# A change to a kernel

A Trainium2 kernel in Tile for eight cores. Each change is traced through the code before it is run; then its result is given, and at the end why.

## The inputs

From the reference program:

~~~python
D_MODEL = 1024
BATCH = 1
SEQ = 512
DEPTH = 2
EPS = 1e-6
HEAD_DIM = 64
MIX_WIDTH = D_MODEL
N_GROUPS = 4
GROUP_WIDTH = MIX_WIDTH // N_GROUPS
POOL_WINDOWS = (2, 4, 8, 16)
POOL_GROUP = GROUP_WIDTH // len(POOL_WINDOWS)
SWA_Q_HEADS = GROUP_WIDTH // HEAD_DIM
SWA_KV_HEADS = 2
SWA_GQA = SWA_Q_HEADS // SWA_KV_HEADS
SWA_WINDOW = 128
SWA_BLOCK = SWA_WINDOW
CONV_WIDTH = 3
DIFF_HEADS = GROUP_WIDTH // HEAD_DIM
DIFF_QK_DIM = HEAD_DIM // 2
DIFF_V_DIM = HEAD_DIM
Q_BLOCK = 128
SPLITS = (GROUP_WIDTH,
          SWA_Q_HEADS * HEAD_DIM, SWA_KV_HEADS * HEAD_DIM, SWA_KV_HEADS * HEAD_DIM,
          GROUP_WIDTH, GROUP_WIDTH, GROUP_WIDTH,
          DIFF_HEADS * 2 * DIFF_QK_DIM, DIFF_HEADS * 2 * DIFF_QK_DIM, DIFF_HEADS * DIFF_V_DIM)
IN_PROJ_WIDTH = sum(SPLITS)
PEER_HEADS = 8
PEER_KEYS = 128
PEER_EXPERTS = PEER_KEYS * PEER_KEYS
PEER_QUERY_DIM = 256
PEER_HALF = PEER_QUERY_DIM // 2
PEER_TOPK = 16
PEER_TOKEN_BLOCK = 128
_drawn_inputs = setup_float32
def setup_float32(seed: int = 0) -> dict:
    key = jax.random.key(0)
    ks = jax.random.split(key, 24)
    nrm = lambda k, shape, scale: jax.random.normal(k, shape, jnp.float32) * scale
    gain = lambda k, shape: 1.0 + 0.02 * jax.random.normal(k, shape, jnp.float32)
    L = DEPTH
    return {
        "x": nrm(ks[0], (BATCH, SEQ, D_MODEL), 1.0),
        "norm1_g": gain(ks[1], (L, D_MODEL)),
        "w_in": nrm(ks[2], (L, D_MODEL, IN_PROJ_WIDTH), D_MODEL ** -0.5),
        "w_pool": nrm(ks[3], (L, len(POOL_WINDOWS), POOL_GROUP, POOL_GROUP), POOL_GROUP ** -0.5),
        "swa_q_norm": gain(ks[4], (L, HEAD_DIM)),
        "swa_k_norm": gain(ks[5], (L, HEAD_DIM)),
        "swa_sinks": nrm(ks[6], (L, SWA_Q_HEADS), 1.0),
        "conv_w": nrm(ks[7], (L, CONV_WIDTH, GROUP_WIDTH), CONV_WIDTH ** -0.5),
        "diff_q_norm": gain(ks[8], (L, DIFF_QK_DIM)),
        "diff_k_norm": gain(ks[9], (L, DIFF_QK_DIM)),
        "lam_q1": nrm(ks[10], (L, DIFF_QK_DIM), 0.1),
        "lam_k1": nrm(ks[11], (L, DIFF_QK_DIM), 0.1),
        "lam_q2": nrm(ks[12], (L, DIFF_QK_DIM), 0.1),
        "lam_k2": nrm(ks[13], (L, DIFF_QK_DIM), 0.1),
        "out_norm_g": gain(ks[14], (L, MIX_WIDTH)),
        "w_out": nrm(ks[15], (L, MIX_WIDTH, D_MODEL), MIX_WIDTH ** -0.5),
        "norm2_g": gain(ks[16], (L, D_MODEL)),
        "w_query": nrm(ks[17], (L, D_MODEL, PEER_HEADS * PEER_QUERY_DIM), D_MODEL ** -0.5),
        "sub_keys": nrm(ks[18], (L, 2, PEER_KEYS, PEER_HALF), PEER_HALF ** -0.5),
        "peer_u": nrm(ks[19], (L, PEER_EXPERTS, D_MODEL), D_MODEL ** -0.5),
        "peer_v": nrm(ks[20], (L, PEER_EXPERTS, D_MODEL), PEER_HEADS ** -0.5),
    }
def setup_float32(seed=0):
    import zlib
    import numpy as np
    out = dict(_drawn_inputs(seed))
    spreads = {}
    factors = {'swa_q_norm': 2.946,
     'swa_k_norm': 2.768,
     'swa_sinks': 8.0,
     'diff_q_norm': 2.854,
     'diff_k_norm': 2.723}
    for name, (base, spread) in spreads.items():
        noise = np.random.default_rng([zlib.crc32(name.encode()), seed]).standard_normal(out[name].shape)
        drawn = base * np.exp(spread * noise) if base else spread * noise
        out[name] = __import__('jax').numpy.asarray(drawn.astype(out[name].dtype))
    for name, factor in factors.items():
        out[name] = (out[name] * factor).astype(out[name].dtype)
    return out
def setup_inputs():
    return {k: jnp.asarray(v).astype(jnp.bfloat16) for k, v in setup_float32(0).items()}
~~~

## The kernel

This version passes the check below. Parts that the changes do not touch are left out, as marked.

~~~python
import math
import numpy as np
import concourse.bass as bass
from concourse import mybir
BF = mybir.dt.bfloat16
F32 = mybir.dt.float32
HF = mybir.dt.float16
U32 = mybir.dt.uint32
OP = mybir.AluOpType
AF = mybir.ActivationFunctionType
AX = mybir.AxisListType
RG = [list(range(8))]
ALL = ("core_a", "core_b", "hbm")
EPS = 1e-6
NEG = -1.0e30
def input_shard_spec():
    return {
        "x": (None, ALL, None),
        "w_query": (None, None, ALL),
        "peer_u": (None, ALL, None),
        "peer_v": (None, ALL, None),
    }
# ... lines 23 to 57 left out
        bs = np.where((dist >= 0) & (dist < 128), -sb * dist, NEG)
        b0 = np.where(j >= 128, bs, NEG)
# ... lines 60 to 69 left out
        per.append(np.concatenate([bs, b0, kd, own, prev], axis=1))
        first.append(own0)
    return shared_arr.astype(np.float32), offs, np.stack(per).astype(np.float32), np.stack(first).astype(np.float16)
CELLS = ((0, 1, 16), (1, 1, 8), (2, 2, 5), (4, 4, 3), (8, 8, 1))
POFF = {"bs": (0, 256), "b0": (256, 256), "kd": (512, 512), "own": (1024, 128), "prev": (1152, 128)}
def kernel(tc, ins, outs):
    nc = tc.nc
    V, S, PE = nc.vector, nc.scalar, nc.tensor
# ... lines 78 to 93 left out
    with tc.tile_pool(name="cst", bufs=1) as cst, \
            tc.tile_pool(name="wk", bufs=1) as wk, \
            tc.tile_pool(name="big", bufs=1) as big, \
            tc.tile_pool(name="psa", bufs=4, space=bass.MemoryType.PSUM) as psa, \
            tc.tile_pool(name="psb", bufs=2, space=bass.MemoryType.PSUM) as psb, \
            tc.manual_schedule():
        def P1(shape, dt=F32):
            return psa.tile(shape, dt, name="p1", tag="p1")
        def P2(shape, dt=F32):
            return psb.tile(shape, dt, name="p2", tag="p2")
        def W(shape, dt, name, bufs=1, tag=None):
            return wk.tile(shape, dt, name=name, tag=tag or name, bufs=bufs)
        def load(out_, in_, eng=None, after=None):
            d = (eng or nc.sync).dma_start(out=out_, in_=in_)
            if after is not None:
                tc.add_manual_dep(d.ins, after.ins.name, mybir.DependencyInfo(mybir.DependencyClass.Sync, mybir.DependencyReason.DATA), reason="paced load")
            return d
        x_nat = wk.tile([64, 1024], BF, name="x_nat", tag="rsnd", bufs=2)
        load(x_nat[:], ins["x"][0])
        sh = cst.tile([128, sh_np.shape[1]], BF, name="sh")
        load(sh[:], sh_d[:])
        def C(k):
            o, n = OFFS[k]
            return sh[:, o:o + n]
        ident = C("ident")
        epsc = cst.tile([128, 1], F32, name="epsc")
        V.memset(epsc[:], EPS)
        g1s, g2s = [], []
        small = [dict(), dict()]
        def load_gain(name, l):
            t = cst.tile([128, 8], BF, name="%s%d_b" % (name, l))
            load(t[:], ins[name][l].rearrange("(c p) -> p c", p=128), S if name == "norm1_g" and l == 0 else None)
            return t
        g1 = [load_gain("norm1_g", 0), None]
        def wi_loads(l):
            t = W([128, 8, 640], BF, "wi")
            src = ins["w_in"][l]
            def sl(j, off):
                return lambda after=None: load(t[:, :, j * 64:j * 64 + 64], src[:, bass.ds(off, 64)].rearrange("(c p) f -> p c f", p=128), after=after)
            return t, [sl(2, kv * 64 + 512), sl(3, uu * 64 + 1792), sl(0, uu * 64 + 256), sl(1, uu * 64 + 1536),
                       sl(7, uu * 64), sl(8, kv * 64 + 640), sl(9, uu * 64 + 2048),
                       sl(4, uu * 64 + 768), sl(5, uu * 64 + 1280), sl(6, uu * 64 + 1024)]
        wi, wl = wi_loads(0)
        for f in wl[:4]:
            f()
        def PC(k):
            o, n = POFF[k]
            return per[:, o:o + n]
        def small_loads(l, eng=None):
            d = {}
            nm = lambda s: "%s%d" % (s, l)
            gq = cst.tile([128, 2], BF, name=nm("gq"))
            V.memset(gq[:], 0.0)
            load(gq[0:64, 0:1], ins["swa_q_norm"][l].unsqueeze(1), eng)
            load(gq[64:96, 0:1], ins["diff_q_norm"][l].unsqueeze(1))
            load(gq[96:128, 0:1], ins["diff_q_norm"][l].unsqueeze(1), eng)
            load(gq[0:64, 1:2], ins["swa_k_norm"][l].unsqueeze(1))
            load(gq[64:96, 1:2], ins["diff_k_norm"][l].unsqueeze(1), eng)
            load(gq[96:128, 1:2], ins["diff_k_norm"][l].unsqueeze(1))
            d["gq"] = gq
            snb = cst.tile([128, 1], BF, name=nm("snb"))
            load(snb[:], ins["swa_sinks"][l][bass.ds(uu, 1)].unsqueeze(0).broadcast_to([128, 1]))
            d["snb"] = snb
            lamv = cst.tile([128, 4, 32], BF, name=nm("lamv"))
            for j, n in enumerate(("lam_q1", "lam_k1", "lam_q2", "lam_k2")):
                load(lamv[:, j, :], ins[n][l].unsqueeze(0).broadcast_to([128, 32]), eng if j % 2 else None)
            d["lamv"] = lamv
            cwb = cst.tile([64, 3], BF, name=nm("cwb"))
            load(cwb[:], ins["conv_w"][l][:, bass.ds(uu * 64, 64)].rearrange("k c -> c k"))
            d["cwb"] = cwb
            wp = cst.tile([64, 64], BF, name=nm("wp"))
            load(wp[:], ins["w_pool"][l][bass.ds(uu, 1)].rearrange("o c d -> c (o d)"))
            d["wp"] = wp
            gyb = cst.tile([128, 2], BF, name=nm("gyb"))
            og = ins["out_norm_g"][l]
            for m in range(4):
                load(gyb[(m % 2) * 64:(m % 2) * 64 + 64, m // 2:m // 2 + 1], og[bass.ds(uu * 64 + m * 256, 64)].unsqueeze(1))
            d["gyb"] = gyb
            skn = cst.tile([128, 2, 128], BF, name=nm("skn"))
            load(skn[:], ins["sub_keys"][l].rearrange("c k h -> k c h"))
            d["skn"] = skn
            return d
        def small_a(l, d):
            nm = lambda s: "%s%d" % (s, l)
            gq = d["gq"]
            g4 = cst.tile([128, 4], F32, name=nm("g4"))
            V.memset(g4[:], 0.0)
            V.tensor_scalar(g4[0:64, 0:1], gq[0:64, 0:1], 64.0 ** -0.5, None, OP.mult)
            V.tensor_scalar(g4[64:96, 1:2], gq[64:96, 0:1], 32.0 ** -0.5, None, OP.mult)
            V.tensor_scalar(g4[96:128, 2:3], gq[96:128, 0:1], 32.0 ** -0.5, None, OP.mult)
            V.tensor_copy(g4[:, 3:4], gq[:, 1:2])
            d["g4"] = g4
            sn = cst.tile([128, 1], F32, name=nm("sn"))
            V.tensor_copy(sn[:], d["snb"][:])
            d["sn"] = sn
        def small_b(l, d):
            nm = lambda s: "%s%d" % (s, l)
            lamv = d["lamv"]
            pr = cst.tile([128, 2, 32], F32, name=nm("lampr"))
            V.tensor_tensor(pr[:], lamv[:, 0::2, :], lamv[:, 1::2, :], OP.mult)
            ls = cst.tile([128, 4], F32, name=nm("lams"))
            V.tensor_reduce(ls[:, 0:2], pr[:], AX.X, OP.add)
            S.activation(ls[:, 2:4], ls[:, 0:2], AF.Exp)
            li = 0.8 - 0.6 * math.exp(-0.3 * l)
            nl = cst.tile([128, 1], F32, name=nm("nlam"))
            V.tensor_tensor(nl[:], ls[:, 3:4], ls[:, 2:3], OP.subtract)
            V.tensor_scalar(nl[:], nl[:], -li, None, OP.add)
            d["nlam"] = nl
            cw = cst.tile([64, 3], F32, name=nm("cw"))
            V.tensor_copy(cw[:], d["cwb"][:])
            dg = cst.tile([64, 3, 64], BF, name=nm("dgw"))
            for k in range(3):
                V.tensor_scalar(dg[:, k, :], ident[0:64, 0:64], cw[:, k:k + 1], None, OP.mult)
            d["dgw"] = dg
        def small_c(l, d):
            nm = lambda s: "%s%d" % (s, l)
            li = 0.8 - 0.6 * math.exp(-0.3 * l)
            gy = cst.tile([128, 2], F32, name=nm("gy"))
            V.tensor_copy(gy[:], d["gyb"][:])
            V.tensor_scalar(gy[64:128, 1:2], d["gyb"][64:128, 1:2], 1.0 - li, None, OP.mult)
            d["gy"] = gy
            ps = P1([128, 2, 128], BF)
            for c in range(2):
                PE.transpose(ps[:, c, :], d["skn"][:, c, :], ident)
            skT = cst.tile([128, 2, 128], BF, name=nm("skT"))
            V.tensor_copy(skT[:], ps[:])
            d["skT"] = skT
        def W2K(name):
            return big.tile([128, 1024], BF, name=name, tag="w2k", bufs=34)
        def wo_loads(l):
            ts, fs = [], []
            for u in range(4):
                for j in range(2):
                    t = W2K("wo")
                    ts.append(t)
                    for h in range(2):
                        r = j * 512 + h * 256 + u * 64
                        fs.append(lambda after=None, t=t, h=h, r=r: load(t[h * 64:h * 64 + 64, :], ins["w_out"][l, r:r + 64, :], after=after))
            return ts, fs
        def load_wq(l, after=None):
            t = W([128, 8, 256], BF, "wq")
            load(t[:], ins["w_query"][l].rearrange("(c p) f -> p c f", p=128), after=after)
            return t
        def load_u(l, k, after=None):
            t = W2K("un")
            load(t[:], ins["peer_u"][l, k * 128:(k + 1) * 128, :], after=after)
            return t
        def load_v(l, k, after=None):
            t = W2K("vt")
            load(t[:], ins["peer_v"][l, k * 128:(k + 1) * 128, :], after=after)
            return t
        def transpose_u(un, k):
            ps = P1([128, 8, 128], BF)
            for c in range(8):
                PE.transpose(ps[:, c, :], un[:, c * 128:(c + 1) * 128], ident)
            t = big.tile([128, 8, 128], BF, name="ut", tag="w2k", bufs=34)
            if k % 2:
                V.tensor_copy(t[:], ps[:])
            else:
                S.copy(t[:], ps[:])
            return t
        def coll(out_, in_, sem_kw=None, **kw):
            with tc.collective(replica_groups=RG, shared_outs=[out_], sems=1) as cc:
                (r,) = cc.sems
                inc = cc.remote_dma_broadcast_einops(out_, in_, remote_sem=r, **kw)
                cc.wait_inc(r, inc, acquire=[out_])
        def rsqrt(dst, src):
            S.activation(dst, src, AF.Ln, bias=epsc[:, 0:1])
            S.activation(dst, dst, AF.Exp, scale=-0.5)
        def warm(n):
            ps = P1([128, 512])
            for _ in range(n):
                PE.matmul(ps[:], lhsT=ident, rhs=sh[:, 0:512], start=True, stop=True)
        def norm_T(x32, g, xa, t0, n):
            sq = W([128, 8, n], BF, "sqn%d" % n)
            S.activation(sq[:], x32[:, :, t0:t0 + n], AF.Square)
            ms = P1([128, n])
            for c in range(8):
                PE.matmul(ms[:], lhsT=C("ones"), rhs=sq[:, c, :], start=(c == 0), stop=(c == 7))
            xg = W([128, 8, n], F32, "xg", bufs=2, tag="rs")
            V.tensor_tensor(xg[:], x32[:, :, t0:t0 + n], g[:].unsqueeze(2).broadcast_to([128, 8, n]), OP.mult)
            rs = W([128, n], F32, "rsn%d" % n)
            rsqrt(rs[:], ms[:])
            xn = W([128, 8, n], HF, "xn%d" % n)
            last = V.tensor_tensor(xn[:], xg[:], rs[:].unsqueeze(1).broadcast_to([128, 8, n]), OP.mult)
            coll(xa[:].rearrange("p c (r t) -> p c r t", r=8)[:, :, :, t0:t0 + n], xn[:], repeat="R p c t -> S p c R t")
            return last
        def new_xa():
            return W([128, 8, 512], HF, "xa")
        xps = P1([128, 8, 64], BF)
        for c in range(8):
            PE.transpose(xps[:, c, :], x_nat[:, c * 128:(c + 1) * 128], ident[0:64, 0:64])
        S.preload_act_table_set("natural_log_exp_and_others")
        x32 = W([128, 8, 64], F32, "x32", bufs=2)
# ... lines 288 to 294 left out
        per = cst.tile([128, per_np.shape[2]], BF, name="per")
        load(per[:], per_d[bass.ds(uu, 1)].rearrange("o p f -> p (o f)"))
        own0 = cst.tile([128, 128], HF, name="own0")
        load(own0[:], first_d[bass.ds(uu, 1)].rearrange("o p f -> p (o f)"))
        sm = small_loads(0, S)
        uns = [load_u(0, k) for k in range(10)]
        wo, wl = wo_loads(0)
        for f in wl:
# ... lines 303 to 307 left out
        tkt = cst.tile([128, 182], U32, name="tkt")
        load(tkt[:], tk_d[:])
        iot = cst.tile([128, 128, 16], BF, name="iot")
        load(iot[:].rearrange("p a b -> p (a b)"), io_d[:])
        zt = cst.tile([128, 16], BF, name="zt")
        V.memset(zt[:], 0.0)
        for l in range(2):
            uts = {}
            def turn(*ks):
                for k in ks:
                    uts[k] = transpose_u(uns[k], k)
            small_a(l, sm)
            if l == 1:
                turn(0, 1, 2)
                small_b(l, sm)
                small_c(l, sm)
                turn(3, 4, 5, 6)
            def proj(c0, m):
                ps = P1([m, 512])
                for c in range(8):
                    last = PE.matmul(ps[:], lhsT=wi[:, c, c0:c0 + m], rhs=xa[:, c, :], start=(c == 0), stop=(c == 7))
                return ps, last
            def sqr(ps):
                sq = W([128, 512], BF, "sq2", bufs=2)
                S.activation(sq[:], ps, AF.Square)
                return sq
            def stat(sq, blk):
                ms = P1([128, 512])
                PE.matmul(ms[:], lhsT=C(blk), rhs=sq[:], start=True, stop=True)
                rs = W([128, 512], F32, "rs", bufs=2)
                rsqrt(rs[:], ms[:])
                return rs
            vt = W([128, 4, 192], HF, "vtok")
            def vproj(n):
                ps = P1([128, 192])
                for c in range(8):
                    PE.matmul(ps[:], lhsT=xa[:, c, n * 128:(n + 1) * 128], rhs=wi[:, c, 448:640], start=(c == 0), stop=(c == 7))
                (V.tensor_copy if n == 0 else S.copy)(vt[:, n, :], ps[:])
            kps, ki = proj(128, 128)
            if l == 1:
                uns += [load_u(1, k, ki) for k in range(10, 16)]
            ksq = sqr(kps[:])
            qps, _ = proj(0, 128)
            qsq = sqr(qps[:])
            krs = stat(ksq, "blkq")
            vproj(0)
            qrs = stat(qsq, "blkq")
            kn = W([128, 512], HF, "kn")
            V.scalar_tensor_tensor(kn[:], kps[:], sm["g4"][:, 3:4], krs[:], OP.mult, OP.mult)
            qn = []
            for j in range(3):
                t = W([128, 512], HF, "qn%d" % j)
                V.scalar_tensor_tensor(t[:], qps[:], sm["g4"][:, j:j + 1], qrs[:], OP.mult, OP.mult)
                qn.append(t)
            vproj(1)
            sps = P2([128, 4, 256])
            for n in range(4):
                PE.matmul(sps[:, n, :], lhsT=ident, rhs=PC("b0" if n == 0 else "bs"), start=True, stop=False)
                k0 = 0 if n == 0 else (n - 1) * 128
                PE.matmul(sps[:, n, 128 if n == 0 else 0:256], lhsT=qn[0][:, n * 128:(n + 1) * 128], rhs=kn[:, k0:(n + 1) * 128], start=False, stop=True)
            mx = W([128, 4], F32, "mx")
            V.tensor_reduce(mx[:], sps[:], AX.X, OP.max)
            nm = W([128, 4], F32, "nm")
            V.tensor_scalar(nm[:], mx[:], sm["sn"][:, 0:1], -1.0, OP.max, OP.mult)
            pb = W([128, 4, 256], HF, "pb", tag="ob")
            se = W([128, 4], F32, "se")
            es = W([128, 4], F32, "es")
            S.activation(es[:], nm[:], AF.Exp, bias=sm["sn"][:, 0:1])
            for n in range(4):
                S.activation(pb[:, n, :], sps[:, n, :], AF.Exp, bias=nm[:, n:n + 1], accum_out=se[:, n:n + 1])
            dws = [None] * 4
            def diff_scores(n):
                nk = (n + 1) * 128
                dps = P1([128, 2, 256]) if n < 2 else P2([128, 2, 512])
                for m in range(2):
                    PE.matmul(dps[:, m, 0:nk], lhsT=C("sel2"), rhs=PC("kd")[:, 0:nk], start=True, stop=False)
                    PE.matmul(dps[:, m, nk - 128:nk], lhsT=ident, rhs=C("tri"), start=False, stop=False)
                    PE.matmul(dps[:, m, 0:nk], lhsT=qn[1 + m][:, n * 128:(n + 1) * 128], rhs=kn[:, 0:nk], start=False, stop=True)
                dm = W([128, 2], F32, "dm", bufs=4)
                V.tensor_reduce(dm[:], dps[:, :, 0:nk], AX.X, OP.max, negate=True)
                pd = W([128, 2, 512], HF, "pd", bufs=4, tag="wr")
                sd = W([128, 2], F32, "sd", bufs=4)
                for m in range(2):
                    S.activation(pd[:, m, 0:nk], dps[:, m, 0:nk], AF.Exp, bias=dm[:, m:m + 1], accum_out=sd[:, m:m + 1])
                dws[n] = (pd, sd)
            def diff_diag(n):
                pd, sd = dws[n]
                rd = W([128, 2], F32, "rd", bufs=4)
                V.reciprocal(rd[:], sd[:])
                V.tensor_tensor(rd[:, 1:2], rd[:, 1:2], sm["nlam"][:], OP.mult)
                dd = W([128, 2, 128], HF, "dd", bufs=4)
                for m in range(2):
                    V.tensor_scalar(dd[:, m, :], ident, rd[:, m:m + 1], None, OP.mult)
                dws[n] = (pd, dd)
            diff_scores(0)
            diff_scores(1)
            diff_scores(3)
            vproj(2)
            vproj(3)
            if l == 0:
                small_b(l, sm)
            hc, _ = proj(256, 128)
            cs = W([64, 512], F32, "cs", bufs=2, tag="ai")
            S.copy(cs[:], hc[64:128, :])
            zc = W([64, 514], HF, "zc")
            bps, _ = proj(384, 64)
            bs = W([64, 512], F32, "bsb", bufs=2, tag="ai")
            S.copy(bs[:], bps[:])
            V.tensor_tensor(es[:], es[:], se[:], OP.add)
            V.reciprocal(es[:], es[:])
            db = W([128, 4, 128], HF, "db")
            for n in range(4):
                V.tensor_scalar(db[:, n, :], ident, es[:, n:n + 1], None, OP.mult)
            diff_scores(2)
            V.memset(zc[:, 0:2], 0.0)
            V.tensor_tensor(zc[:, 2:514], hc[0:64, :], cs[:], OP.mult)
            dps2 = P1([64, 512])
            for n in range(4):
                PE.matmul(dps2[:, n * 128:(n + 1) * 128], lhsT=vt[:, n, 0:64], rhs=own0[:] if n == 0 else PC("own"), start=True, stop=(n == 0))
                if n:
                    PE.matmul(dps2[:, n * 128:(n + 1) * 128], lhsT=vt[:, n - 1, 0:64], rhs=PC("prev"), start=False, stop=True)
            dpl = W([64, 512], HF, "dpl")
            S.copy(dpl[:], dps2[:])
            wtb = W([128, 4, 2, 128], HF, "wtb", tag="ws")
            tps = P2([128, 4, 2, 128])
            for n in range(4):
                for j in range(2):
                    PE.matmul(tps[:, n, j, :], lhsT=pb[:, n, j * 128:(j + 1) * 128], rhs=db[:, n, :], start=True, stop=True)
            diff_diag(0)
            diff_diag(1)
            V.tensor_copy(wtb[:, 0:2], tps[:, 0:2])
            S.copy(wtb[:, 2:4], tps[:, 2:4])
            diff_diag(3)
            diff_diag(2)
            y0 = P1([128, 512])
            PE.matmul(y0[0:64, :], lhsT=sm["wp"][:], rhs=dpl[:], start=True, stop=True)
            y1 = P1([128, 512])
            for k in range(3):
                PE.matmul(y1[0:64, :], lhsT=sm["dgw"][:, k, :], rhs=zc[:, k:k + 512], start=(k == 0), stop=(k == 2))
            wds = {}
            def diff_tr(n):
                pd, dd = dws[n]
                tp = P1([128, 4, 128])
                for kb in range(n + 1):
                    for m in range(2):
                        PE.matmul(tp[:, kb, :], lhsT=pd[:, m, kb * 128:(kb + 1) * 128], rhs=dd[:, m, :], start=(m == 0), stop=(m == 1))
                wd = W([128, 4, 128], HF, "wd", bufs=2)
                (V.tensor_copy if n % 2 else S.copy)(wd[:, 0:n + 1, :], tp[:, 0:n + 1, :])
                wds[n] = wd
            def diff_pv(n):
                for kb in range(n + 1):
                    PE.matmul(y1[64:128, n * 128:(n + 1) * 128], lhsT=vt[:, kb, 128:192], rhs=wds[n][:, kb, :], start=(kb == 0), stop=(kb == n))
            ysb = W([128, 2, 512], F32, "ysb", tag="oa")
            yn = W([128, 8, 2, 64], HF, "yn", bufs=2, tag="rr")
            def ystat(j, c0, c1):
                sq = W([128, 512], BF, "sq2", bufs=2)
                S.activation(sq[:, c0:c1], ysb[:, j, c0:c1], AF.Square)
                ms = P1([128, 512])
                PE.matmul(ms[:, c0:c1], lhsT=C("blk6"), rhs=sq[:, c0:c1], start=True, stop=True)
                rs = W([128, 512], F32, "rs", bufs=2)
                rsqrt(rs[:, c0:c1], ms[:, c0:c1])
                V.scalar_tensor_tensor(yn[:, c0 // 64:c1 // 64, j, :], ysb[:, j, c0:c1].rearrange("p (s t) -> p s t", t=64), sm["gy"][:, j:j + 1],
                                       rs[:, c0:c1].rearrange("p (s t) -> p s t", t=64), OP.mult, OP.mult)
            diff_tr(0)
            diff_tr(1)
            for n in range(4):
                js = (1,) if n == 0 else (0, 1)
                for j in js:
                    PE.matmul(y0[64:128, n * 128:(n + 1) * 128], lhsT=vt[:, n - 1 + j, 64:128], rhs=wtb[:, n, j, :], start=(j == js[0]), stop=(j == 1))
            if l == 0:
                small_c(l, sm)
            V.tensor_copy(ysb[:, 0, :], y0[:])
            diff_pv(0)
            diff_pv(1)
            diff_tr(3)
            V.tensor_tensor(ysb[0:64, 1, :], y1[0:64, :], bs[:], OP.mult)
            diff_tr(2)
            V.tensor_copy(ysb[64:128, 1, 0:256], y1[64:128, 0:256])
            ystat(0, 0, 512)
            diff_pv(3)
            diff_pv(2)
            V.tensor_copy(ysb[64:128, 1, 256:512], y1[64:128, 256:512])
            ystat(1, 0, 256)
            ystat(1, 256, 512)
            yr = W([128, 8, 128], HF, "yr", bufs=2, tag="rr")
            coll(yr[:], yn[:].rearrange("p s j t -> p s (j t)"), rearrange="R p S f -> S p R f")
            turn(*((0, 1, 2, 3) if l == 0 else (7, 8, 9, 10)))
            ops = P1([128, 8, 64])
            for c in range(8):
                for u in range(4):
                    for j in range(2):
                        PE.matmul(ops[:, c, :], lhsT=wo[u * 2 + j][:, c * 128:(c + 1) * 128], rhs=yr[:, 2 * u, j * 64:(j + 1) * 64],
                                  start=(u == 0 and j == 0), stop=(u == 3 and j == 1))
            xm = W([128, 8, 64], F32, "xm")
            V.tensor_tensor(xm[:], ops[:], x32[:], OP.add)
            xa = new_xa()
            norm_T(xm, g2[l], xa, 0, 64)
            turn(*(range(4, 12) if l == 0 else range(11, 16)))
            if l == 0:
                warm(2)
            else:
                xmh = W([128, 8, 64], BF, "xmh", tag="qn0")
                V.tensor_copy(xmh[:], xm[:])
                xml = W([128, 8, 64], BF, "xml", tag="qn1")
                V.tensor_tensor(xml[:], xm[:], xmh[:], OP.subtract)
                xrp = P2([128, 8, 128])
                for c in range(8):
                    PE.matmul(xrp[0:64, c, :], lhsT=xmh[:, c, :], rhs=ident, start=True, stop=True)
                for c in range(8):
                    PE.matmul(xrp[64:128, c, :], lhsT=xml[:, c, :], rhs=ident, start=True, stop=True)
                xr = W([128, 1024], BF, "xr", tag="rs", bufs=2)
                V.tensor_copy(xr[:], xrp[:].rearrange("p c d -> p (c d)"))
                warm(2)
            S.preload_act_table(AF.Gelu)
            qT = W([128, 2, 4, 8, 16], HF, "qT")
            for c2 in range(2):
                ps = P1([128, 512])
                for c in range(8):
                    PE.matmul(ps[:], lhsT=wq[:, c, c2 * 128:(c2 + 1) * 128], rhs=xa[:, c, :], start=(c == 0), stop=(c == 7))
                (S.copy if c2 == 0 else V.tensor_copy)(qT[:, c2].rearrange("p i r t -> p r i t"), ps[:].rearrange("p (r i t) -> p r i t", r=8, i=4))
            gl = W([128, 16, 8, 4, 16], BF, "gl")
            vts = []
            if l == 0:
                wi, wl = wi_loads(1)
            def hidden(k):
                ps = P1([128, 512])
                for c in range(8):
                    last = PE.matmul(ps[:], lhsT=uts[k][:, c, :], rhs=xa[:, c, :], start=(c == 0), stop=(c == 7))
                vts.append(load_v(l, k, last))
                if l == 0 and k < 10:
                    wl[k](last)
                S.activation(gl[:, k].rearrange("p r i t -> p (r i t)"), ps[:], AF.Gelu)
            hidden(0)
            sk = P2([128, 4, 2, 128])
            for i in range(4):
                for c2 in range(2):
                    PE.matmul(sk[:, i, c2, :], lhsT=qT[:, c2, i].rearrange("p r t -> p (r t)"), rhs=sm["skT"][:, c2, :], start=True, stop=True)
            ske = W([128, 8, 128], F32, "ske", tag="oa")
            v16 = W([128, 2, 4, 16], F32, "v16")
            tmp = W([128, 128], F32, "tkt1", bufs=2)
            for i in range(4):
                V.scalar_tensor_tensor(ske[:, 2 * i:2 * i + 2].bitcast(U32), sk[:, i].bitcast(U32), 0xFFFFFF80,
                                       tkt[:, 0:128].unsqueeze(1).broadcast_to([128, 2, 128]), OP.bitwise_and, OP.bitwise_or)
                for c2 in range(2):
                    src = ske[:, 2 * i + c2, :]
                    V.max(v16[:, c2, i, 0:8], src)
                    tmp = W([128, 128], F32, "tkt1", bufs=2)
                    V.match_replace(tmp[:], v16[:, c2, i, 0:8], src, -3.0e38)
                    V.max(v16[:, c2, i, 8:16], tmp[:])
            for k in range(1, 6):
                hidden(k)
                if l == 0 and k < 5:
                    turn(11 + k)
            ixi = W([128, 2, 4, 16], U32, "ixi")
            V.tensor_scalar(ixi[:], v16[:].bitcast(U32), 127, None, OP.bitwise_and)
            ixf = W([128, 8, 16], BF, "ixf")
            V.tensor_copy(ixf[:], ixi[:].rearrange("p c g k -> p (c g) k"))
            ixw = W([128, 8, 16, 16], BF, "ixw", bufs=2, tag="ai")
            S.copy(ixw[:], ixf[:].unsqueeze(3).broadcast_to([128, 8, 16, 16]))
            cd = W([128, 4, 54], F32, "cd")
            o = 0
            for a0, na, nb_ in CELLS:
                V.tensor_tensor(cd[:, :, o:o + na * nb_].rearrange("p g (a b) -> p g a b", a=na),
                                v16[:, 0, :, a0:a0 + na].unsqueeze(3).broadcast_to([128, 4, na, nb_]),
                                v16[:, 1, :, 0:nb_].unsqueeze(2).broadcast_to([128, 4, na, nb_]), OP.add)
                o += na * nb_
            V.scalar_tensor_tensor(cd[:].bitcast(U32), cd[:].bitcast(U32), 0xFFFFFF00,
                                   tkt[:, 128:182].unsqueeze(1).broadcast_to([128, 4, 54]), OP.bitwise_and, OP.bitwise_or)
            bv = W([128, 4, 16], F32, "bv")
            for i in range(4):
                V.max(bv[:, i, 0:8], cd[:, i, :])
                tmp = W([128, 54], F32, "tkt2", bufs=2)
                V.match_replace(tmp[:], bv[:, i, 0:8], cd[:, i, :], -3.0e38)
                V.max(bv[:, i, 8:16], tmp[:])
            ab = W([128, 2, 4, 16], U32, "ab")
            V.tensor_scalar(ab[:, 0], bv[:].bitcast(U32), 4, 15, OP.logical_shift_right, OP.bitwise_and)
# ... lines 584 to 589 left out
            S.activation(th[:], yv[:], AF.Tanh, scale=0.5)
            eq = W([128, 8, 16, 16], BF, "eq", bufs=2, tag="ai")
            V.tensor_tensor(eq[:], C("iot16").rearrange("p (x k) -> p x k", x=16).unsqueeze(1).broadcast_to([128, 8, 16, 16]),
                            abf[:].unsqueeze(2).broadcast_to([128, 8, 16, 16]), OP.is_equal)
            V.tensor_tensor(eq[:], eq[:], ixw[:], OP.mult)
# ... lines 595 to 620 left out
            def onehots(i):
                oa = W([128, 128, 16], BF, "oa")
                ob = W([128, 128, 16], BF, "ob")
                V.tensor_tensor(oa[:], iot[:], sl[:, 0, i].unsqueeze(1).broadcast_to([128, 128, 16]), OP.is_equal)
                V.tensor_tensor(ob[:], iot[:], sl[:, 1, i].unsqueeze(1).broadcast_to([128, 128, 16]), OP.is_equal)
                V.tensor_tensor(ob[:], ob[:], sl[:, 2, i].unsqueeze(1).broadcast_to([128, 128, 16]), OP.mult)
                oab[i] = (oa, ob)
            wrs = {}
            def spread(i):
                oa, ob = oab[i]
                ws = W([128, 8, 16, 16], BF, "ws")
                for q4 in range(4):
                    wp_ = P1([128, 4, 128])
                    for t4 in range(4):
                        t = q4 * 4 + t4
                        PE.matmul(wp_[:, t4, :], lhsT=ob[:, :, t], rhs=oa[:, :, t], start=True, stop=True)
                    S.copy(ws[:, :, :, q4 * 4:q4 * 4 + 4].rearrange("p s l t -> p t s l"), wp_[:].rearrange("p t (s l) -> p t s l", s=8))
                wr = W([128, 8, 16, 16], BF, "wr", bufs=4)
                coll(wr[:].rearrange("p r l t -> p r (l t)"), ws[:].rearrange("p s l t -> p s (l t)"), rearrange="R p S f -> S p R f")
                wrs[i] = wr
            ais = {}
            def gated(i):
                ai = W([128, 16, 8, 16], BF, "ai", bufs=2)
                for h in range(2):
                    V.tensor_tensor(ai[:, h * 8:h * 8 + 8], gl[:, h * 8:h * 8 + 8, :, i, :],
                                    wrs[i][:, :, h * 8:h * 8 + 8, :].rearrange("p r l t -> p l r t"), OP.mult)
                ais[i] = ai
# ... lines 648 to 724 left out
            def hook0():
                spread(2)
                gated(1)
                S.preload_act_table_set("natural_log_exp_and_others")
                onehots(3)
# ... lines 730 to 747 left out
~~~

## The check

Each version is built for the chip and then run in the instruction-level simulator with its race detector on. The run must end, and the outputs must be finite and agree with the reference within bounds. A version can fail by a data race, a semaphore race, a deadlock, NaN or inf, wrong values, a read of memory that it has not written, or a refusal by the build. The simulator fills memory that was never written with NaN and refuses most reads of bytes that still belong to an earlier tile. Tile gives a tile its slot at its first write; tiles of one tag take their slots in the order in which the code first writes them, while other ready work may be reordered; a deadlock over slots is found when the kernel is built.

## Change 1, to the kernel above

~~~diff
--- before.py
+++ after.py
@@ -133,24 +133,27 @@
             return t, [sl(2, kv * 64 + 512), sl(3, uu * 64 + 1792), sl(0, uu * 64 + 256), sl(1, uu * 64 + 1536),
                        sl(7, uu * 64), sl(8, kv * 64 + 640), sl(9, uu * 64 + 2048),
                        sl(4, uu * 64 + 768), sl(5, uu * 64 + 1280), sl(6, uu * 64 + 1024)]
+        def gq_loads(l, eng=None):
+            gq = cst.tile([128, 2], BF, name="gq%d" % l)
+            V.memset(gq[:], 0.0)
+            load(gq[0:64, 0:1], ins["swa_q_norm"][l].unsqueeze(1), eng)
+            load(gq[64:96, 0:1], ins["diff_q_norm"][l].unsqueeze(1), eng)
+            load(gq[96:128, 0:1], ins["diff_q_norm"][l].unsqueeze(1), eng)
+            load(gq[0:64, 1:2], ins["swa_k_norm"][l].unsqueeze(1), eng)
+            load(gq[64:96, 1:2], ins["diff_k_norm"][l].unsqueeze(1), eng)
+            load(gq[96:128, 1:2], ins["diff_k_norm"][l].unsqueeze(1), eng)
+            return gq
+        gq0 = gq_loads(0, S)
         wi, wl = wi_loads(0)
         for f in wl[:4]:
             f()
         def PC(k):
             o, n = POFF[k]
             return per[:, o:o + n]
-        def small_loads(l, eng=None):
+        def small_loads(l, eng=None, gq=None):
             d = {}
             nm = lambda s: "%s%d" % (s, l)
-            gq = cst.tile([128, 2], BF, name=nm("gq"))
-            V.memset(gq[:], 0.0)
-            load(gq[0:64, 0:1], ins["swa_q_norm"][l].unsqueeze(1), eng)
-            load(gq[64:96, 0:1], ins["diff_q_norm"][l].unsqueeze(1))
-            load(gq[96:128, 0:1], ins["diff_q_norm"][l].unsqueeze(1), eng)
-            load(gq[0:64, 1:2], ins["swa_k_norm"][l].unsqueeze(1))
-            load(gq[64:96, 1:2], ins["diff_k_norm"][l].unsqueeze(1), eng)
-            load(gq[96:128, 1:2], ins["diff_k_norm"][l].unsqueeze(1))
-            d["gq"] = gq
+            d["gq"] = gq or gq_loads(l)
             snb = cst.tile([128, 1], BF, name=nm("snb"))
             load(snb[:], ins["swa_sinks"][l][bass.ds(uu, 1)].unsqueeze(0).broadcast_to([128, 1]))
             d["snb"] = snb
@@ -176,12 +179,10 @@
         def small_a(l, d):
             nm = lambda s: "%s%d" % (s, l)
             gq = d["gq"]
-            g4 = cst.tile([128, 4], F32, name=nm("g4"))
-            V.memset(g4[:], 0.0)
+            g4 = cst.tile([128, 2], F32, name=nm("g4"))
             V.tensor_scalar(g4[0:64, 0:1], gq[0:64, 0:1], 64.0 ** -0.5, None, OP.mult)
-            V.tensor_scalar(g4[64:96, 1:2], gq[64:96, 0:1], 32.0 ** -0.5, None, OP.mult)
-            V.tensor_scalar(g4[96:128, 2:3], gq[96:128, 0:1], 32.0 ** -0.5, None, OP.mult)
-            V.tensor_copy(g4[:, 3:4], gq[:, 1:2])
+            V.tensor_scalar(g4[64:128, 0:1], gq[64:128, 0:1], 32.0 ** -0.5, None, OP.mult)
+            V.tensor_copy(g4[:, 1:2], gq[:, 1:2])
             d["g4"] = g4
             sn = cst.tile([128, 1], F32, name=nm("sn"))
             V.tensor_copy(sn[:], d["snb"][:])
@@ -296,7 +297,7 @@
         load(per[:], per_d[bass.ds(uu, 1)].rearrange("o p f -> p (o f)"))
         own0 = cst.tile([128, 128], HF, name="own0")
         load(own0[:], first_d[bass.ds(uu, 1)].rearrange("o p f -> p (o f)"))
-        sm = small_loads(0, S)
+        sm = small_loads(0, S, gq0)
         uns = [load_u(0, k) for k in range(10)]
         wo, wl = wo_loads(0)
         for f in wl:
@@ -321,7 +322,7 @@
                 turn(0, 1, 2)
                 small_b(l, sm)
                 small_c(l, sm)
-                turn(3, 4, 5, 6)
+                turn(3, 4)
             def proj(c0, m):
                 ps = P1([m, 512])
                 for c in range(8):
@@ -331,50 +332,32 @@
                 sq = W([128, 512], BF, "sq2", bufs=2)
                 S.activation(sq[:], ps, AF.Square)
                 return sq
-            def stat(sq, blk):
-                ms = P1([128, 512])
-                PE.matmul(ms[:], lhsT=C(blk), rhs=sq[:], start=True, stop=True)
-                rs = W([128, 512], F32, "rs", bufs=2)
-                rsqrt(rs[:], ms[:])
-                return rs
             vt = W([128, 4, 192], HF, "vtok")
             def vproj(n):
                 ps = P1([128, 192])
                 for c in range(8):
                     PE.matmul(ps[:], lhsT=xa[:, c, n * 128:(n + 1) * 128], rhs=wi[:, c, 448:640], start=(c == 0), stop=(c == 7))
-                (V.tensor_copy if n == 0 else S.copy)(vt[:, n, :], ps[:])
+                V.tensor_copy(vt[:, n, :], ps[:])
             kps, ki = proj(128, 128)
             if l == 1:
                 uns += [load_u(1, k, ki) for k in range(10, 16)]
             ksq = sqr(kps[:])
             qps, _ = proj(0, 128)
             qsq = sqr(qps[:])
-            krs = stat(ksq, "blkq")
+            msp = P2([128, 2, 512])
+            def stat(sq, j):
+                PE.matmul(msp[:, j, :], lhsT=C("blkq"), rhs=sq[:], start=True, stop=True)
+                rs = W([128, 512], F32, "rs", bufs=2)
+                rsqrt(rs[:], msp[:, j, :])
+                return rs
+            krs = stat(ksq, 0)
             vproj(0)
-            qrs = stat(qsq, "blkq")
+            qrs = stat(qsq, 1)
             kn = W([128, 512], HF, "kn")
-            V.scalar_tensor_tensor(kn[:], kps[:], sm["g4"][:, 3:4], krs[:], OP.mult, OP.mult)
-            qn = []
-            for j in range(3):
-                t = W([128, 512], HF, "qn%d" % j)
-                V.scalar_tensor_tensor(t[:], qps[:], sm["g4"][:, j:j + 1], qrs[:], OP.mult, OP.mult)
-                qn.append(t)
+            V.scalar_tensor_tensor(kn[:], kps[:], sm["g4"][:, 1:2], krs[:], OP.mult, OP.mult)
+            qn = W([128, 512], HF, "qn0")
+            V.scalar_tensor_tensor(qn[:], qps[:], sm["g4"][:, 0:1], qrs[:], OP.mult, OP.mult)
             vproj(1)
-            sps = P2([128, 4, 256])
-            for n in range(4):
-                PE.matmul(sps[:, n, :], lhsT=ident, rhs=PC("b0" if n == 0 else "bs"), start=True, stop=False)
-                k0 = 0 if n == 0 else (n - 1) * 128
-                PE.matmul(sps[:, n, 128 if n == 0 else 0:256], lhsT=qn[0][:, n * 128:(n + 1) * 128], rhs=kn[:, k0:(n + 1) * 128], start=False, stop=True)
-            mx = W([128, 4], F32, "mx")
-            V.tensor_reduce(mx[:], sps[:], AX.X, OP.max)
-            nm = W([128, 4], F32, "nm")
-            V.tensor_scalar(nm[:], mx[:], sm["sn"][:, 0:1], -1.0, OP.max, OP.mult)
-            pb = W([128, 4, 256], HF, "pb", tag="ob")
-            se = W([128, 4], F32, "se")
-            es = W([128, 4], F32, "es")
-            S.activation(es[:], nm[:], AF.Exp, bias=sm["sn"][:, 0:1])
-            for n in range(4):
-                S.activation(pb[:, n, :], sps[:, n, :], AF.Exp, bias=nm[:, n:n + 1], accum_out=se[:, n:n + 1])
             dws = [None] * 4
             def diff_scores(n):
                 nk = (n + 1) * 128
@@ -382,7 +365,8 @@
                 for m in range(2):
                     PE.matmul(dps[:, m, 0:nk], lhsT=C("sel2"), rhs=PC("kd")[:, 0:nk], start=True, stop=False)
                     PE.matmul(dps[:, m, nk - 128:nk], lhsT=ident, rhs=C("tri"), start=False, stop=False)
-                    PE.matmul(dps[:, m, 0:nk], lhsT=qn[1 + m][:, n * 128:(n + 1) * 128], rhs=kn[:, 0:nk], start=False, stop=True)
+                    r = slice(64 + m * 32, 96 + m * 32)
+                    PE.matmul(dps[:, m, 0:nk], lhsT=qn[r, n * 128:(n + 1) * 128], rhs=kn[r, 0:nk], start=False, stop=True)
                 dm = W([128, 2], F32, "dm", bufs=4)
                 V.tensor_reduce(dm[:], dps[:, :, 0:nk], AX.X, OP.max, negate=True)
                 pd = W([128, 2, 512], HF, "pd", bufs=4, tag="wr")
@@ -400,44 +384,60 @@
                     V.tensor_scalar(dd[:, m, :], ident, rd[:, m:m + 1], None, OP.mult)
                 dws[n] = (pd, dd)
             diff_scores(0)
+            sps = P2([128, 4, 256])
+            for n in range(4):
+                PE.matmul(sps[:, n, :], lhsT=ident, rhs=PC("b0" if n == 0 else "bs"), start=True, stop=False)
+                k0 = 0 if n == 0 else (n - 1) * 128
+                PE.matmul(sps[:, n, 128 if n == 0 else 0:256], lhsT=qn[0:64, n * 128:(n + 1) * 128], rhs=kn[0:64, k0:(n + 1) * 128], start=False, stop=True)
+            mx = W([128, 4], F32, "mx")
+            nm = W([128, 4], F32, "nm")
+            pb = W([128, 4, 256], HF, "pb", tag="ob")
+            se = W([128, 4], F32, "se")
+            es = W([128, 4], F32, "es")
+            for h in (0, 2):
+                V.tensor_reduce(mx[:, h:h + 2], sps[:, h:h + 2], AX.X, OP.max)
+                V.tensor_scalar(nm[:, h:h + 2], mx[:, h:h + 2], sm["sn"][:, 0:1], -1.0, OP.max, OP.mult)
+                for n in (h, h + 1):
+                    S.activation(pb[:, n, :], sps[:, n, :], AF.Exp, bias=nm[:, n:n + 1], accum_out=se[:, n:n + 1])
+            S.activation(es[:], nm[:], AF.Exp, bias=sm["sn"][:, 0:1])
             diff_scores(1)
             diff_scores(3)
             vproj(2)
             vproj(3)
-            if l == 0:
-                small_b(l, sm)
-            hc, _ = proj(256, 128)
-            cs = W([64, 512], F32, "cs", bufs=2, tag="ai")
-            S.copy(cs[:], hc[64:128, :])
-            zc = W([64, 514], HF, "zc")
-            bps, _ = proj(384, 64)
-            bs = W([64, 512], F32, "bsb", bufs=2, tag="ai")
-            S.copy(bs[:], bps[:])
             V.tensor_tensor(es[:], es[:], se[:], OP.add)
             V.reciprocal(es[:], es[:])
             db = W([128, 4, 128], HF, "db")
             for n in range(4):
                 V.tensor_scalar(db[:, n, :], ident, es[:, n:n + 1], None, OP.mult)
+            hc, _ = proj(256, 128)
+            cs = W([64, 512], F32, "cs", bufs=2, tag="ai")
+            S.copy(cs[:], hc[64:128, :])
             diff_scores(2)
-            V.memset(zc[:, 0:2], 0.0)
-            V.tensor_tensor(zc[:, 2:514], hc[0:64, :], cs[:], OP.mult)
             dps2 = P1([64, 512])
             for n in range(4):
                 PE.matmul(dps2[:, n * 128:(n + 1) * 128], lhsT=vt[:, n, 0:64], rhs=own0[:] if n == 0 else PC("own"), start=True, stop=(n == 0))
                 if n:
                     PE.matmul(dps2[:, n * 128:(n + 1) * 128], lhsT=vt[:, n - 1, 0:64], rhs=PC("prev"), start=False, stop=True)
+            if l == 0:
+                small_b(l, sm)
+            zc = W([64, 514], HF, "zc")
+            V.memset(zc[:, 0:2], 0.0)
+            V.tensor_tensor(zc[:, 2:514], hc[0:64, :], cs[:], OP.mult)
             dpl = W([64, 512], HF, "dpl")
-            S.copy(dpl[:], dps2[:])
+            V.tensor_copy(dpl[:], dps2[:])
             wtb = W([128, 4, 2, 128], HF, "wtb", tag="ws")
             tps = P2([128, 4, 2, 128])
             for n in range(4):
                 for j in range(2):
                     PE.matmul(tps[:, n, j, :], lhsT=pb[:, n, j * 128:(j + 1) * 128], rhs=db[:, n, :], start=True, stop=True)
+            bps, _ = proj(384, 64)
             diff_diag(0)
             diff_diag(1)
+            diff_diag(3)
             V.tensor_copy(wtb[:, 0:2], tps[:, 0:2])
             S.copy(wtb[:, 2:4], tps[:, 2:4])
-            diff_diag(3)
+            bs = W([64, 512], F32, "bsb", bufs=2, tag="ai")
+            S.copy(bs[:], bps[:])
             diff_diag(2)
             y0 = P1([128, 512])
             PE.matmul(y0[0:64, :], lhsT=sm["wp"][:], rhs=dpl[:], start=True, stop=True)
@@ -451,7 +451,7 @@
                 for kb in range(n + 1):
                     for m in range(2):
                         PE.matmul(tp[:, kb, :], lhsT=pd[:, m, kb * 128:(kb + 1) * 128], rhs=dd[:, m, :], start=(m == 0), stop=(m == 1))
-                wd = W([128, 4, 128], HF, "wd", bufs=2)
+                wd = W([128, 4, 128], HF, "wd", bufs=4)
                 (V.tensor_copy if n % 2 else S.copy)(wd[:, 0:n + 1, :], tp[:, 0:n + 1, :])
                 wds[n] = wd
             def diff_pv(n):
@@ -459,9 +459,7 @@
                     PE.matmul(y1[64:128, n * 128:(n + 1) * 128], lhsT=vt[:, kb, 128:192], rhs=wds[n][:, kb, :], start=(kb == 0), stop=(kb == n))
             ysb = W([128, 2, 512], F32, "ysb", tag="oa")
             yn = W([128, 8, 2, 64], HF, "yn", bufs=2, tag="rr")
-            def ystat(j, c0, c1):
-                sq = W([128, 512], BF, "sq2", bufs=2)
-                S.activation(sq[:, c0:c1], ysb[:, j, c0:c1], AF.Square)
+            def ystat(j, c0, c1, sq):
                 ms = P1([128, 512])
                 PE.matmul(ms[:, c0:c1], lhsT=C("blk6"), rhs=sq[:, c0:c1], start=True, stop=True)
                 rs = W([128, 512], F32, "rs", bufs=2)
@@ -476,22 +474,27 @@
                     PE.matmul(y0[64:128, n * 128:(n + 1) * 128], lhsT=vt[:, n - 1 + j, 64:128], rhs=wtb[:, n, j, :], start=(j == js[0]), stop=(j == 1))
             if l == 0:
                 small_c(l, sm)
+            diff_tr(3)
+            diff_tr(2)
             V.tensor_copy(ysb[:, 0, :], y0[:])
+            V.tensor_tensor(ysb[0:64, 1, :], y1[0:64, :], bs[:], OP.mult)
+            sq0 = W([128, 512], BF, "sq2", bufs=2)
+            S.activation(sq0[:], y0[:], AF.Square)
             diff_pv(0)
             diff_pv(1)
-            diff_tr(3)
-            V.tensor_tensor(ysb[0:64, 1, :], y1[0:64, :], bs[:], OP.mult)
-            diff_tr(2)
-            V.tensor_copy(ysb[64:128, 1, 0:256], y1[64:128, 0:256])
-            ystat(0, 0, 512)
             diff_pv(3)
             diff_pv(2)
-            V.tensor_copy(ysb[64:128, 1, 256:512], y1[64:128, 256:512])
-            ystat(1, 0, 256)
-            ystat(1, 256, 512)
+            sq1 = W([128, 512], BF, "sq2", bufs=2)
+            S.activation(sq1[0:64, :], ysb[0:64, 1, :], AF.Square)
+            for h in range(2):
+                S.activation(sq1[64:128, h * 256:h * 256 + 256], y1[64:128, h * 256:h * 256 + 256], AF.Square)
+                V.tensor_copy(ysb[64:128, 1, h * 256:h * 256 + 256], y1[64:128, h * 256:h * 256 + 256])
+                if h == 0:
+                    ystat(0, 0, 512, sq0)
+                ystat(1, h * 256, h * 256 + 256, sq1)
             yr = W([128, 8, 128], HF, "yr", bufs=2, tag="rr")
             coll(yr[:], yn[:].rearrange("p s j t -> p s (j t)"), rearrange="R p S f -> S p R f")
-            turn(*((0, 1, 2, 3) if l == 0 else (7, 8, 9, 10)))
+            turn(*((0, 1, 2, 3) if l == 0 else (5, 6, 7, 8)))
             ops = P1([128, 8, 64])
             for c in range(8):
                 for u in range(4):
@@ -502,7 +505,7 @@
             V.tensor_tensor(xm[:], ops[:], x32[:], OP.add)
             xa = new_xa()
             norm_T(xm, g2[l], xa, 0, 64)
-            turn(*(range(4, 12) if l == 0 else range(11, 16)))
+            turn(*(range(4, 12) if l == 0 else range(9, 14)))
             if l == 0:
                 warm(2)
             else:
@@ -556,8 +559,8 @@
                     V.max(v16[:, c2, i, 8:16], tmp[:])
             for k in range(1, 6):
                 hidden(k)
-                if l == 0 and k < 5:
-                    turn(11 + k)
+                if k < (5 if l == 0 else 3):
+                    turn((11 if l == 0 else 13) + k)
             ixi = W([128, 2, 4, 16], U32, "ixi")
             V.tensor_scalar(ixi[:], v16[:].bitcast(U32), 127, None, OP.bitwise_and)
             ixf = W([128, 8, 16], BF, "ixf")
~~~

### Trace

1. Hunks in order.
 - gq loads move into `gq_loads`, called early for layer 0 with all six loads on the ScalarE queue.
 - `g4` shrinks from four columns to two.
 - Layer 1 turns move: 0–2, 3–4, 5–8, 9–13, then 14 and 15 beside `hidden`.
 - `stat` uses one P2 tile `msp` (two banks). `vproj` always copies on VectorE.
 - One `qn` replaces three; the score matmuls slice partitions 0:64, 64:96 and 96:128.
 - `sps` moves after `diff_scores(0)`, with max and exp in halves.
 - `small_b`, `hc`, `zc`, `bps`, `bs`, `db` are reordered.
 - `wd` goes to four buffers.
 - `ystat` takes a ready-made `sq`; squares come from PSUM for `y0` and for `y1[64:128]`.

2. `gq0`: is it written before it is read? `V.memset(gq[:], 0.0)` covers the tile, and six DMAs fill rows 0:64, 64:96 and 96:128 of columns 0 and 1. Every cell is covered and the regions are disjoint. Tile orders memset, DMAs and the readers in `small_a`. `load` and `cst` are defined above the call, and `uu` is not used in it. `gq or gq_loads(l)` tests a tile object; no printed line gives it a false value. Even a false value would make a second tile with the same contents. A call for layer 1 without `gq` takes `gq_loads(1)` and gets the same data.

3. `g4`: column 0 rows 0:64 hold the swa gain times 64^-0.5, and rows 64:128 hold the diff gain times 32^-0.5; column 1 is `gq[:, 1:2]`. All 256 cells are written, so dropping the memset leaves nothing unwritten. Readers are `g4[:, 1:2]` for `kn` and `g4[:, 0:1]` for `qn`, matching the new layout. No printed line still reads column 2 or 3.

4. Values of the scores. Previously `qn[0]` was zero outside 0:64, `qn[1]` outside 64:96 and `qn[2]` outside 96:128, each contracted over 128 rows of `kn`. Now `qn[0:64]` meets `kn[0:64]`, and `r` is 64:96 for m=0 and 96:128 for m=1. The dropped products were zeros, so the sums are equal.

5. Are these operands legal? `lhsT=qn[96:128, ...]` and `rhs=kn[96:128, ...]` share a start partition, K=32. The Trainium skill's TensorE page gives row positions 0/32/64/96 and measured four K=32 row tiles, so 96 is a proper position. K=64 at 0 is already the shape of the `wp` matmul. Both operands are fp16.

6. Could row tiles collide in one PSUM bank? The PSUM page warns that writes from different row tiles into one bank × quadrant collide. For n<2, `dps` is 2×256 fp32 = 2 KiB, so m=0 and m=1 share a bank. The PE order there is sel2 (K=128), tri (128), rows 64:96, then sel2 (128), tri (128), rows 96:128. Between the tile at 64 and the tile at 96 stand two full-height matmuls that occupy every row group, and matmuls complete in program order. A full matmul is not a disjoint row tile: it needs rows 64–95 itself. For n=2 and 3 each m has its own bank. In `sps`, two n share a bank; each K=64 matmul has a K=128 `ident` matmul before it and another after it, except the last. No two disjoint row tiles are ever neighbours on a bank. What remains is whether a checker treats nested tiles as disjoint; nothing printed suggests so.

7. Written bits. `dps` m=1 with start=True clears the bank's bits after m=0's last matmul, so nothing of m=0 remains to be added. `sps` n=1 likewise starts after n=0 ends. `msp[:, 0]` and `msp[:, 1]` are separate banks with one start=True matmul each.

8. P2 slots (two). The order is `msp`, `sps`, `dps(3)`, `dps(2)`, `tps`. `dps(3)` needs `msp` free: its last reader is the ScalarE Ln in `qrs`, issued earlier. `dps(2)` needs `sps` free: its exps are issued before `diff_scores(1)`. `tps` needs `dps(3)` free: its exps are earlier too. Every wait points backwards.

9. P1 slots (four). `kps`, `qps`, v0, v1, then `dps(0)` needs one of their slots: v0 is released by its copy and `kps` by `kn`, both earlier on VectorE. `hc` stays until the `zc` product; meanwhile `dps2` takes another slot. `bps` follows `tps`, and its readers are ahead of `y0` and `y1`. Then `y0` and `y1` hold two slots, and tr(0), tr(1), `small_c`, tr(3), tr(2) rotate through the other two, each evacuated by a copy issued right after it. The first `ms` comes after `y0`'s readers and the tr copies. No later-issued reader is needed.

10. Softmax halves. `mx[:, 0:2]`, `nm[:, 0:2]`, exps for n=0,1; then columns 2:4. `es` reads all of `nm` after both halves, and `es += se` comes after all four `accum_out`. The halves of `sps` are separate 2 KiB banks, so VectorE on half 2 does not meet ScalarE on half 1.

11. Moved reads. `small_b` now precedes `diff_diag(0)`, the first reader of `nlam`, and precedes the `dgw` matmuls. `zc[:, 0:2]` is set before `y1`. `bs` is written before `y1[0:64] * bs`. `cs` and `bs` are both in tag `ai` with two slots; `cs` is dead after `zc`.

12. `wd` with four buffers: all of tr(0), tr(1), tr(3), tr(2) precede `diff_pv(0)`. With two buffers tr(3) would need a release by pv(0), which is issued later; with four it does not. The rise is 2 KiB, less 1 KiB as tag `qn2` goes; tag `qn1` now serves only `xml`, and `xmh` at 1024 bytes fits `qn0` after `diff_scores(2)`. The total cannot be formed, and the growth is 1 KiB.

13. Squares. `sq0` reads all of `y0` on ScalarE while VectorE copies `y0` to `ysb`: one bank, two engines, reads colliding too by the PSUM page. Tile orders any same-bank pair of two engines within a tensor, so these serialise. The same holds for `y1[64:128]` in the h loop. The last writer of `y1` is `diff_pv(2)`, issued before the loop. For h=0, `sq1[0:64]` is whole and `sq1[64:128, 0:256]` is written; `ystat(1, 0, 256)` reads just those. h=1 fills 256:512. `sq0` and `sq1` are the two `sq2` slots, both free of `ksq` and `qsq`. `rs` in the third `ystat` waits for the first one's `yn` write, issued earlier. `yn` gets j=0 all, j=1 both halves, before `coll`.

14. Turns in layer 1: 0–2, 3–4, 5–8, 9–13, then k=1 gives 14 and k=2 gives 15: sixteen, each once. `hidden(k)` for k up to 5 needs only indices up to 5. `uns` has 16 entries after `ki`. Tag w2k: at `hidden(0)` there are 14 ut and 2 un, and a few vt join: far below 34. A turn adds one and frees one. The `S.copy` of 14 runs with the Gelu set active, and copy is in every set.

15. Weighing: no unwritten read, reversed wait or changed value was found. The riskiest new access is the K=32 matmul at partitions 96:128 adding into a bank that the tile at 64 wrote; the full-height `C("sel2")` and `ident` matmuls between them close it. The forecast is that the check is passed, with small doubt over row tiling and space.

Verdict before the run: it passes the check (chance of passing: 82 in 100).

### Result

The version failed with a data race.

~~~text
concourse.bass_interp.WorkerRaceCondition: Worker process crashed during simulation: 1 (exit code 1), 2 (exit code 1), 3 (exit code 1), 4 (exit code 1), 5 (exit code 1), 6 (exit code 1), 7 (exit code 1), 8 (exit code 1)
Worker 1 raised bass_rust.PsumBankConflict: PSUM bank conflict (core 0): PE WRITE(p1_344) and the earlier PE WRITE(p1_344) both use PSUM bank 3, partitions 0-31, and nothing orders them: the earlier instruction is PE instruction #132 and engine PE is only synchronized with PE instructions through #110. PSUM collision: two Tensor Engine matmuls from different row tiles (stationary operands at SBUF partitions 64 and 96, tiling mode 32x128) write the same PSUM bank quadrant (partitions 0-127 and 0-127) without ordering. The PE array runs different row tiles of one tiling mode concurrently; on trn [cut]
Prior Instruction I-347 :  PE Matmult out=[dt.float32@p1_344_set:[[512, 128], [1, 128]]] in=[dt.float16@kn_330_set+32768:[[512, 32], [1, 128]], dt.float16@qn0_332_set+32768:[[512, 32], [1, 128]]] start_tensor_calc=False stop_tensor_calc=True tile_size=(32, 128) tile_position=(64, 0) ldweights=False  layer=timed_kernel
Current Instruction I-350 :  PE Matmult out=[dt.float32@p1_344_set+256:[[512, 128], [1, 128]]] in=[dt.float16@kn_330_set+49152:[[512, 32], [1, 128]], dt.float16@qn0_332_set+49152:[[512, 32], [1, 128]]] start_tensor_calc=False stop_tensor_calc=True tile_size=(32, 128) tile_position=(96, 0) ldweights=False  update:S[PE_88]+=6 layer=timed_kernel
Prior Instruction Traceback:
File "kernel.py", line 386, in kernel
diff_scores(0)
File "kernel.py", line 369, in diff_scores
PE.matmul(dps[:, m, 0:nk], lhsT=qn[r, n * 128:(n + 1) * 128], rhs=kn[r, 0:nk], start=False, stop=True)
~~~

## Trying a fix

The message names PE writes I-347 and I-350 to `p1_344`, PSUM bank 3, with stationary operands at SBUF partitions 64 and 96; its text is cut after "on trn". In `diff_scores(0)` the `P1([128, 2, 256])` tile is 2 x 256 x 4 = 2048 bytes, one bank, and m=1 starts at element 256. The changed lines `r = slice(64 + m * 32, 96 + m * 32)` and the matmul on `qn[r, ...]` put m=0 and m=1 on different row tiles. Step 6 let the full-height matmuls between them count as ordering, but PE is synchronized only through #110. A repair must part the two m by bank. `diff_scores(1)` has the same slip. `P2([128, 2, 512])`, already used for n=2 and 3, parts them and leaves the joint reduction whole. In `sps` every K=64 operand starts at partition 0.

~~~diff
--- before.py
+++ after.py
@@ -362,5 +362,5 @@
             def diff_scores(n):
                 nk = (n + 1) * 128
-                dps = P1([128, 2, 256]) if n < 2 else P2([128, 2, 512])
+                dps = P2([128, 2, 512])
                 for m in range(2):
                     PE.matmul(dps[:, m, 0:nk], lhsT=C("sel2"), rhs=PC("kd")[:, 0:nk], start=True, stop=False)
~~~

Each m now has its own 2 KiB bank for every n, so row tiles 64 and 96 no longer share one within a tile. P2 order becomes `msp`, dps(0), `sps`, dps(1), dps(3), dps(2), `tps`; each slot waits for exps or a Ln issued earlier, so no deadlock is expected, and PSUM stays at eight banks. The remaining risk is a later fault that the early stop hid, such as a row tile in a reused bank. Chance of passing: 86 in 100.

The patched version passed the check.

The run confirms that one bank for each m in `diff_scores(0)` and `diff_scores(1)` removes the conflict; the patched version was not run on a chip. The patch cures the fault and keeps the partition slices. Separate banks are not the only repair, as "must part the two m by bank" has it: a real wait between the two writes would order them as well. The patch adds a slot wait: with two P2 slots, `dps` of n=1 must wait for the exps of n=0, where each had its own P1 slot. No other printed place needs mending.

## Why change 1 failed

The Trainium skill's PSUM page measured error 1004 or silently wrong sums for TensorE writes from different row tiles of one tiling mode into one bank × quadrant. Before the change the zeroed columns of `g4` kept all 128 rows in each score matmul, so `dps` met no 32-row tiles and both m could share a bank. For n ≥ 2 each m had its own. Whether the full-height matmuls in between would keep the two tiles apart on a chip was not run.

The trace in hindsight. Step 6 went wrong. It found the shared bank and both row tiles, then closed with "No two disjoint row tiles are ever neighbours on a bank", taking adjacency as the test. The rule asks for synchronization between the writes, since matmuls on different row tiles may run at the same time. Tile does not help here: it gives two TensorE writes to one bank queue order only, which is not enough across row tiles. Step 6's remark that nothing suggested a checker objecting rested on absence.

Step 5 is true: position 96 is legal, but that says nothing about which bank the tiles share. Step 4 is true of the values, yet the zero products also kept the matmuls full height. Step 15 named the right access and repeated the false closing. The patched version keeps the slices and parts the banks, so the slices alone were not the fault. The P2 waits that step 8 traced still point backwards with two more tiles in the rotation. Step 12's 1 KiB is right: `wd` adds 2048 bytes, `qn2` frees 1024.

To carry over. When a zero-masked full-height matmul is replaced by partition slices, list for each output bank and quadrant every row-tile position of the same tiling mode; two different ones need a wait or an explicit drain between their writes, or outputs that do not share that bank and quadrant, and the check does not accept full-height matmuls issued between them as a wait.
